# A change to a kernel

A Trainium2 kernel in raw Bass. Each change is traced through the code before it is run; then its result is given, and at the end why.

## The inputs

From the reference program:

~~~python
D_MODEL = 1024
BATCH = 1
SEQ = 512
DEPTH = 1
DEC_BATCH = 8
DEC_SEQ = 4
PAST_LEN = 1024
PAGE_SIZE = 128
D_A = D_MODEL // 2
G_A = 4
C_G = D_A // G_A
CHUNK = 128
HEAD_DIM = 64
H_G = 8
GROUPS = ((128, 1), (512, 4), (2048, 16))
N_GROUPS = 3
N_HEADS_B = H_G * N_GROUPS
D_QKV = N_HEADS_B * HEAD_DIM
D_B_OUT = H_G * HEAD_DIM
N_KEYS = 129
SUB_BLOCK = 128
ROT_DIM = HEAD_DIM // 4
ROPE_THETA = 500000.0
D_FF = 4 * D_MODEL
D_PLE = 256
D_IN = 2 * D_A + 3 * D_QKV + 2 * D_MODEL
EPS = 1e-6
NEG = -1e30
kernel_name = "gated_gmlp_dilated_attn_decoder_step"
_drawn_inputs = setup_inputs
def setup_inputs(seed: int = 0) -> dict:
    key = jax.random.key(seed)
    ks = jax.random.split(key, 32)
    f32 = jnp.float32
    def nrm(k, shape, scale=1.0):
        return jax.random.normal(k, shape, f32) * scale
    def gain(k, shape):
        return 1.0 + 0.05 * jax.random.normal(k, shape, f32)
    out = {
        "x_prompt": nrm(ks[0], (BATCH, SEQ, D_MODEL)),
        "x_sample": nrm(ks[1], (DEC_BATCH, DEC_SEQ, D_MODEL)),
        "p_prompt": nrm(ks[2], (DEPTH, BATCH, SEQ, D_PLE)),
        "p_sample": nrm(ks[3], (DEPTH, DEC_BATCH, DEC_SEQ, D_PLE)),
        "cache_kv_w128": nrm(ks[4], (DEPTH, DEC_BATCH, 2, min(GROUPS[0][0], PAST_LEN), H_G, HEAD_DIM)),
        "cache_kv_w512": nrm(ks[5], (DEPTH, DEC_BATCH, 2, min(GROUPS[1][0], PAST_LEN), H_G, HEAD_DIM)),
        "cache_kv_w2048": nrm(ks[6], (DEPTH, DEC_BATCH, 2, min(GROUPS[2][0], PAST_LEN), H_G, HEAD_DIM)),
        "g_mix": gain(ks[7], (DEPTH, D_MODEL)),
        "w_in": nrm(ks[8], (DEPTH, D_MODEL, D_IN), D_MODEL ** -0.5),
        "g_v": gain(ks[9], (DEPTH, D_A)),
        "w_s": nrm(ks[10], (DEPTH, G_A, CHUNK, CHUNK), CHUNK ** -0.5),
        "b_s": 1.0 + 0.1 * nrm(ks[11], (DEPTH, G_A, CHUNK)),
        "g_q": gain(ks[12], (DEPTH, HEAD_DIM)),
        "g_k": gain(ks[13], (DEPTH, HEAD_DIM)),
        "w_oa": nrm(ks[14], (DEPTH, D_A, D_MODEL), D_A ** -0.5),
        "w_ob": nrm(ks[15], (DEPTH, D_B_OUT, D_MODEL), D_B_OUT ** -0.5),
        "w_o": nrm(ks[16], (DEPTH, D_MODEL, D_MODEL), D_MODEL ** -0.5),
        "g_ffn": gain(ks[17], (DEPTH, D_MODEL)),
        "w_ff1": nrm(ks[18], (DEPTH, D_MODEL, D_FF), D_MODEL ** -0.5),
        "w_ff2": nrm(ks[19], (DEPTH, D_FF, D_MODEL), D_FF ** -0.5),
        "g_ple": gain(ks[20], (DEPTH, D_MODEL)),
        "w_ple_gate": nrm(ks[21], (DEPTH, D_MODEL, D_MODEL), D_MODEL ** -0.5),
        "w_ple_proj": nrm(ks[22], (DEPTH, D_PLE, D_MODEL), D_PLE ** -0.5),
    }
    return out
def setup_inputs(seed=0):
    import zlib
    import numpy as np
    out = dict(_drawn_inputs(seed))
    spreads = {}
    factors = {'g_q': 8.0, 'g_ple': 23.658}
    for name, (base, spread) in spreads.items():
        noise = np.random.default_rng([zlib.crc32(name.encode()), seed]).standard_normal(out[name].shape)
        drawn = base * np.exp(spread * noise) if base else spread * noise
        out[name] = __import__('jax').numpy.asarray(drawn.astype(out[name].dtype))
    for name, factor in factors.items():
        out[name] = (out[name] * factor).astype(out[name].dtype)
    return out
~~~

## The kernel

This version passes the check below. Parts that the changes do not touch are left out, as marked.

~~~python
import numpy as np
import concourse.bass as bass
from concourse import mybir
from contextlib import ExitStack
F32, F32R, BF16 = mybir.dt.float32, mybir.dt.float32r, mybir.dt.bfloat16
ALU, ACT, AX = mybir.AluOpType, mybir.ActivationFunctionType, mybir.AxisListType
D, SEQ, NB, T = 1024, 512, 8, 4
NS = NB * T
NT = SEQ + NS
HALF = NT // 2
H, HD, NG = 8, 64, 3
WIN = (128, 512, 1024)
QKV = H * NG * HD
DA, DPLE, DFF = 512, 256, 4096
KD = D // 128
# ... lines 16 to 26 left out
P_FF = len(PANELS)
# ... lines 28 to 33 left out
U_FF = len(UNITS)
NFF = 4
FF_PANELS, FF_UNITS = 8, 16
P_PG, U_PG = P_FF + NFF * FF_PANELS, U_FF + NFF * FF_UNITS
# ... lines 38 to 53 left out
def zc(u):
    return sum(STAGED[:u + 1]) + max(0, u + 1 - U_FF)
# ... lines 56 to 149 left out
TINDEX = {}
# ... lines 151 to 185 left out
        TINDEX[job] = n
# ... lines 187 to 211 left out
def build(nc, t):
    ctx = ExitStack()
    with ctx:
# ... lines 215 to 224 left out
        A_X = A_O + KD * NT * 4
        A_R = A_F + 4096 + 8192
# ... lines 227 to 247 left out
        proj = sb("proj", [128, KD, NT], F32, A_QK1)
# ... lines 249 to 266 left out
        xT = sb("xT", [128, KD, NT], F32, A_X)
# ... lines 268 to 274 left out
        xn = sb("xn", [128, 4, D], F32, A_R)
        xs = sb("xs", [NS, D], F32, A_R + 16384)
# ... lines 277 to 288 left out
        A_K = at
        identb = sb("identb", [128, 128], BF16, A_K)
        masks = sb("masks", [128, 5, 128], BF16, A_K + 256)
        ident = sb("ident", [128, 128], F32, A_K + 1792)
# ... lines 293 to 307 left out
        st = sb("st", [128, 2, 32], F32, A_K + 4192)
# ... lines 309 to 323 left out
        gm = pb("gm", [128, 4, 512])
        psT = pb("psT", [128, 2, 512])
        psSO = pb("psSO", [128, 2, 512])
        psS, psO = psSO[:, 0], psSO[:, 1]
        def sem(name):
            return ctx.enter_context(nc.semaphore(name))
# ... lines 330 to 342 left out
        t_ready, t_out, s_ready, max_ready = sem("t_ready"), sem("t_out"), sem("s_ready"), sem("max_ready")
# ... lines 344 to 351 left out
        smp_masked, smp_exp, smp_den = sem("smp_masked"), sem("smp_exp"), sem("smp_den")
        top_row, top_all, top_exp, den_all, acc_ready = sem("top_row"), sem("top_all"), sem("top_exp"), sem("den_all"), sem("acc_ready")
        va_sq, va_rstd, va_done, va_stored = sem("va_sq"), sem("va_rstd"), sem("va_done"), sem("va_stored")
        mix_done, ab_hi, ab_lo = sem("mix_done"), sem("ab_hi"), sem("ab_lo")
# ... lines 356 to 362 stand in the diff
        x2_in, p_in = sem("x2_in"), sem("p_in")
        x_gained, xc_summed, xc_hi_done, xc_lo_done = sem("x_gained"), sem("xc_summed"), sem("xc_hi_done"), sem("xc_lo_done")
        w_summed, part_out = sem("w_summed"), sem("part_out")
        half_ready, half_z, half_x = sem("half_ready"), sem("half_z"), sem("half_x")
        xsq, ss_done, hid_hi, hid_lo = sem("xsq"), sem("ss_done"), sem("hid_hi"), sem("hid_lo")
        n_sum, n_ms, n_pow, n_diag, gate_tanh = (sem("n_sum"), sem("n_ms"), sem("n_pow"), sem("n_diag"), sem("gate_tanh"))
        zeroed, y_nat, y_stored = sem("zeroed"), sem("y_nat"), sem("y_stored")
# ... lines 370 to 451 left out
        def _(sp):
# ... lines 453 to 482 left out
            for a in range(2):
                sp.dma_start(xn[:, a], t["x_prompt"][128 * a:128 * a + 128]).then_inc(x_tile_in[a], 16)
            sp.dma_start(ident[:], t["c_ident"]).then_inc(ident_in, 16)
            load_panel(0)
            for a in range(2, 4):
                sp.dma_start(xn[:, a], t["x_prompt"][128 * a:128 * a + 128]).then_inc(x_tile_in[a], 16)
            sp.dma_start(xs[:], t["x_sample"]).then_inc(x_tile_in[4], 16)
# ... lines 490 to 493 left out
            for s in range(SLOTS):
# ... lines 495 to 534 left out
                if s == 60:
                    sp.dma_start(gv_b[:], t["g_v"].partition_broadcast(128)).then_inc(gates_in, 16)
                    sp.dma_start(bs_b[:], t["b_s"].partition_broadcast(128)).then_inc(gates_in, 16)
                if s == 86:
                    sp.wait_ge(values_used, kind_count(NCH - 1))
                    sp.dma_start(xn[:], t["x_prompt"].rearrange("(b p) d -> p b d", p=128)).then_inc(x2_in, 16)
                    sp.dma_start(xs[:], t["x_sample"]).then_inc(x2_in, 16)
                if s == 89:
                    sp.wait_ge(t_ready, TINDEX[("sb",)] + 1)
                    sp.dma_start(pn[:], t["p_prompt"].rearrange("(b p) d -> p b d", p=128)).then_inc(p_in, 16)
                    sp.dma_start(pns[:], t["p_sample"]).then_inc(p_in, 16)
            for p in range(P_FF, P_PG + 4):
# ... lines 547 to 552 stand in the diff
                    sp.wait_ge(t_out, TINDEX[("y", m1 - 1)] + 1)
                    sp.dma_start(t["y_prompt"].rearrange("(b p) d -> p b d", p=128)[:, :, cols], xn[:, :, cols]).then_inc(y_stored, 16)
            sp.wait_ge(cache_copied, 16 * (64 + 32 + 16))
            for x in range(3):
                sp.wait_ge(fin_stored[x], FIN_STORES[x])
            for g in range(NG):
                wait_values(sp, g)
# ... lines 560 to 566 stand in the diff
            def link(ins):
                steps[0] += 1
                ins.then_inc(act_step, 1)
                act.wait_ge(act_step, steps[0])
# ... lines 571 to 606 left out
            def squares_hi(p, m):
                j, uu = divmod(2 * (p - P_FF) + m, FF_UNITS)
                act.wait_ge(z_used, j * FF_UNITS + zc(U_FF) + uu)
# ... lines 610 to 627 left out
            def evacuate(u):
                p, kind, g, i, sub = UNITS[u]
                act.wait_ge(unit_ready, u + 1)
                if kind in NATURAL:
                    rows = 128 if sub < 2 else NS
# ... lines 633 to 638 left out
                if kind in ("k", "q", "va"):
                    r = stage_slot(u)
                    if sub == 2:
                        nc.scalar.copy(sq[0:NS, r, 256:512], gm[NS:2 * NS, u % 3, 0:256]).then_inc(lo_rows, 1)
# ... lines 643 to 653 left out
                elif kind == "v":
# ... lines 655 to 660 left out
                    else:
                        nc.scalar.copy(Sn[0:NS], gm[NS:2 * NS, u % 3, 0:256]).then_inc(lo_rows, 1)
                    if sub < 2:
                        act.wait_ge(unit_out, u + 1)
                    cols = slice(256 * i, 256 * i + 256)
# ... lines 666 to 672 left out
                elif kind in ("ga", "gb"):
                    if kind == "ga":
# ... lines 675 to 679 left out
                        if m == 4:
                            act.wait_ge(z_used, zc(UNIT["oa", 3]))
                        out = tha[:, m % 4]
                    else:
                        m = 2 * i + sub
                        if m == 0:
                            act.wait_ge(b_ready, 1)
                            act.wait_ge(t_ready, TINDEX[("bt", 3)] + 1)
                        out = thb[:, m]
                    nc.scalar.activation(two(out), src, ACT.Tanh, scale=0.5).then_inc(unit_out, 1)
                elif kind == "pj":
                    if sub == 0:
                        act.wait_ge(h_lo_done, HP)
                    nc.scalar.copy(two(proj[:, sub]), src).then_inc(unit_out, 1)
# ... lines 694 to 701 left out
            def gelu_tanh_of(u):
# ... lines 703 to 705 left out
                rows, n = (128, NT) if kind == "u" else (128, 512) if sub < 2 else (NS, 256)
                nc.scalar.activation(sq[0:rows, r, 0:n], sq[0:rows, r, 0:n], ACT.Tanh, scale=GELU_B).then_inc(gelu_tanh, 1)
# ... lines 708 to 715 left out
            def merged_hi(m):
                act.wait_ge(z_used, zc(UNIT["ob", m]))
                nc.scalar.mul(h_hi[:, m], mA[:, m], 0.5).then_inc(h_hi_done, 1)
            def square_x(m, n, zu):
# ... lines 720 to 722 left out
                nc.scalar.activation(sq[:, m % 2], xT[:, m], ACT.Square).then_inc(xsq, 1)
            def gained_hi(n, m, zu):
# ... lines 725 to 727 left out
                nc.scalar.activation(h_hi[:, m], xT[:, m], ACT.Copy, scale=gcol[:, n + 1, m:m + 1]).then_inc(h_hi_done, 1)
            def take_transposes(job):
                n = TINDEX[job]
                act.wait_ge(t_ready, n + 1)
                src = psT[:, n % 2]
                kind = job[0]
                if kind == "qk":
# ... lines 735 to 745 left out
                    if qk == "k":
                        act.wait_ge(fin_ready, kqn(u) + 1)
                        f = fin[:, sub]
                        cols = slice(256 * i, 256 * i + 256)
                        done = fin_stored[sub]
# ... lines 751 to 768 left out
                elif kind == "ds":
                    nc.scalar.copy(sm[:, 6], src[:, 0:H]).then_inc(t_out, 1)
                elif kind == "sb":
                    v = src[:, 0:4 * NS].rearrange("p (c n) -> p c n", c=4)
                    nc.scalar.copy(x2_hi[:, 4:8, SEQ:NT], v).then_inc(ab_hi, 1)
                    nc.scalar.copy(sq[:, 0, 0:4 * NS], src[:, 0:4 * NS]).then_inc(t_out, 1)
                elif kind == "mix":
                    g = job[1]
                    act.wait_ge(z_used, zc(UNIT["u", 3]))
                    if g >= 1:
                        act.wait_ge(mix_done, g)
                    nc.scalar.copy(sq[:, (g + 1) % 2, 0:SEQ], src).then_inc(t_out, 1)
                elif kind == "mixs":
                    act.wait_ge(z_used, zc(UNIT["u", 3]))
                    nc.scalar.copy(sq[:, 0, 0:4 * NS], src[:, 0:4 * NS]).then_inc(t_out, 1)
                elif kind == "bt":
# ... lines 785 to 788 left out
                    nc.scalar.copy(sq[:, c % 2, 0:SEQ], src).then_inc(t_out, 1)
                elif kind == "x":
                    k = job[1]
                    nc.scalar.copy(xT[:, k, 0:SEQ], src).then_inc(t_out, 1)
                elif kind == "xs":
                    nc.scalar.copy(xT[:, :, SEQ:NT], src[:, 0:KD * NS].rearrange("p (k n) -> p k n", k=KD)).then_inc(t_out, 1)
                elif kind == "p":
                    k = job[1]
                    act.wait_ge(z_used, zc(UNIT["ob", 7]))
                    nc.scalar.copy(pT_hi[:, k, 0:SEQ], src).then_inc(h_hi_done, 1)
                    nc.scalar.copy(sqf[:, k, 0:SEQ], src).then_inc(t_out, 1)
                elif kind == "ps":
                    act.wait_ge(h_lo_done, HP + 2)
                    v = src[:, 0:2 * NS].rearrange("p (k n) -> p k n", k=2)
                    nc.scalar.copy(pT_hi[:, :, SEQ:NT], v).then_inc(h_hi_done, 1)
                    nc.scalar.copy(sqf[:, 0, 0:2 * NS].rearrange("p (k n) -> p k n", k=2), v).then_inc(t_out, 1)
            def take_output(j):
                g, hd, pair = PIECES[j]
                O = (O_blk, O1, O2)[g]
                act.wait_ge(pv_ready, j + 1)
                if j == 24:
                    act.wait_ge(o_moved, 256)
                    act.wait_ge(t_ready, TINDEX[("ws",)] + 1)
# ... lines 812 to 816 left out
                nc.scalar.copy(dst, psO[:, 0:W * n].rearrange("p (a d) -> p a d", d=W)).then_inc(o_out, 1)
            def store_sample_heads(u):
# ... lines 819 to 821 left out
                cols = slice(256 * i, 256 * i + 256)
                dst = t[f"kvs{g}"][:, 0, WIN[g] - T:WIN[g], cols] if qk == "k" else q_rows[g, :, cols]
                act.dma_start(dst, fs).then_inc(fin_stored[2], 16)
            def square_tile(a):
                rows = 128 if a < 4 else NS
                act.wait_ge(x_tile_in[a], 16)
                src = xn[:, a] if a < 4 else xs[:]
                nc.scalar.activation(junk[0:rows], src, ACT.Square, accum_out=st[0:rows, 0, a:a + 1]).then_inc(x_sq, 1)
                act.wait_ge(x_sq, a + 1)
            def tile_half_hi(a, half):
                act.wait_ge(xt_ready, 2 * a + half + 1)
                nc.scalar.copy(h_hi[:, 4 * half:4 * half + 4, 128 * a:128 * a + 128],
                               x_bank(a, half).rearrange("p (k n) -> p k n", k=4)).then_inc(h_hi_done, 1)
# ... lines 835 to 861 left out
            nc.scalar.copy(h_hi[:, :, SEQ:NT], v).then_inc(h_hi_done, KD - 2)
            for s in range(SLOTS):
# ... lines 864 to 898 left out
                for job in SJOBS.get(s, []):
                    j = job[1]
                    g_, hd, pair = PIECES[j]
                    O = (O_blk, O1, O2)[g_]
                    act.wait_ge(max_ready, j + 1)
                    if j >= 2:
                        act.wait_ge(t_ready, TINDEX[("pt", j - 2)] + 1)
# ... lines 906 to 918 left out
                if s == 62:
                    act.wait_ge(t_ready, TINDEX[("qk", UNIT["k", (2, 1, 1)])] + 1)
                    act.wait_ge(fin_stored[0], FIN_STORES[0])
                    act.wait_ge(fin_stored[1], FIN_STORES[1])
                    act.wait_ge(z_used, zc(59))
                    for a in range(5):
                        src = va[:, a] if a < 4 else vas
                        rows = slice(0, 128) if a < 4 else slice(NG * NS, 128)
                        nc.scalar.activation(fin[rows, 0], src, ACT.Square, accum_out=st[rows, 1, a:a + 1]).then_inc(va_sq, 1)
# ... lines 928 to 937 left out
                    for g_ in range(4):
                        act.wait_ge(mix_done, g_ + 2)
                        nc.scalar.copy(x2_hi[:, g_], uT[:, g_]).then_inc(ab_hi, 1)
# ... lines 941 to 953 stand in the diff
                act.wait_ge(z_used, j * FF_UNITS + (zc(U_FF) + uu) - 2)
                r = (zc(U_FF) - 1 + uu) % 2
                nc.scalar.activation(z[:, r].rearrange("p (n c) -> p n c", n=2), banks(u)[:, :, 0:HALF], ACT.Relu).then_inc(unit_out, 1)
# ... lines 957 to 963 left out
            def gain_x(k):
                if k == 0:
                    act.wait_ge(unit_ready, READY[U_FF - 1])
                    act.wait_ge(z_used, zc(UNIT["wo", 7]))
                nc.scalar.activation(x_gain[k // 4][:, k % 4], xT[:, k], ACT.Copy, scale=gcol[:, 1, k:k + 1]).then_inc(x_gained, 1)
# ... lines 969 to 974 left out
            def hidden_panel(p):
# ... lines 976 to 1010 left out
                for sub in range(2):
# ... lines 1012 to 1020 left out
                    if j == NFF - 1:
                        m = 2 * q + sub - 8
                        square_x(m, KD + m, j * FF_UNITS + (zc(U_FF) + 8 + m))
                        gained_hi(1, m, j * FF_UNITS + (zc(U_FF) + 8 + m))
            for p in range(P_FF, P_PG):
                hidden_panel(p)
            for i in range(4):
# ... lines 1028 to 1030 left out
                for sub in range(2):
                    u = U_PG + 2 * i + sub
                    m = 2 * i + sub
                    r = (zc(u) - 1) % 2
                    if m == KD - 1:
                        for half in range(2):
                            act.wait_ge(half_z, half + 1)
                            cols = slice(half * HALF, (half + 1) * HALF)
                            nc.scalar.activation(z[:, r, cols], z[:, r, cols], ACT.Tanh, scale=0.5).then_inc(gate_tanh, 1)
                    else:
                        act.wait_ge(unit_out, u + 1)
# ... lines 1042 to 1048 stand in the diff
                kind, what = STEPS[s][n]
                if kind == "transposes":
                    transposes(what)
                elif kind == "scores":
# ... lines 1053 to 1055 left out
            def between(u, g, groups):
# ... lines 1057 to 1060 left out
                if u == U_PG and g == 4:
                    norm_sum(1)
                if u == U_PG + 1 and g == 2:
                    norm_spread(1)
                if 0 < u < SLOTS and u != UNIT["wo", 0]:
                    n_steps = len(STEPS[u - 1])
                    for n in range(n_steps):
                        at = groups - 1 if STEPS[u - 1][n] == ("transposes", ("m1",)) else max(1, (n + 1) * groups // (n_steps + 1))
# ... lines 1069 to 1133 left out
            def unit(u):
# ... lines 1135 to 1137 left out
                else:
                    b2 = gm[:, 2 * (u % 2):2 * (u % 2) + 2]
# ... lines 1140 to 1156 left out
                        last = block_unit(r, n, 128 * sub, 2, b2, pT_hi, pT_lo, split=split)
            def t_bank(job):
                n = TINDEX[job]
                if n >= 2:
# ... lines 1161 to 1167 stand in the diff
                    for k in range(KD):
                        last = nc.tensor.transpose(gm[:, 3, NS * k:NS * k + NS], xs[:, 128 * k:128 * k + 128], ident[0:NS, 0:NS])
# ... lines 1170 to 1175 stand in the diff
                        last.then_inc(xt_ready, 1)
            def transposes(job):
                kind = job[0]
                out = t_bank(job)
                tr = nc.tensor.transpose
                if kind == "x":
# ... lines 1182 to 1184 left out
                    for a in range(4):
                        last = tr(out[:, 128 * a:128 * a + 128], xn[:, a, 128 * k:128 * k + 128], ident[:])
                elif kind == "xs":
                    for k in range(KD):
                        last = tr(out[:, NS * k:NS * k + NS], xs[:, 128 * k:128 * k + 128], ident[0:NS, 0:NS])
                elif kind == "p":
                    pe.wait_ge(p_in, 32)
                    k = job[1]
                    for a in range(4):
                        last = tr(out[:, 128 * a:128 * a + 128], pn[:, a, 128 * k:128 * k + 128], ident[:])
                elif kind == "ps":
                    for k in range(2):
                        last = tr(out[:, NS * k:NS * k + NS], pns[:, 128 * k:128 * k + 128], ident[0:NS, 0:NS])
# ... lines 1198 to 1231 left out
                elif kind == "mix":
                    g = job[1]
                    pe.wait_ge(va_done, 5)
                    pe.wait_ge(t_out, TINDEX[("ws",)] + 1)
# ... lines 1236 to 1247 left out
                last.then_inc(t_ready, 1)
            def scores(job):
# ... lines 1250 to 1252 left out
                if j in (0, 16, 24):
                    pe.wait_ge(t_out, TINDEX[("qk", UNIT["k", (g, 1, 1)])] + 1)
# ... lines 1255 to 1260 left out
                if g:
                    blocks = [(128 * a, slice(128 * a, 128 * a + 128), slice(128 * a, 128 * a + 128)) for a in range(4)]
                else:
                    blocks = []
# ... lines 1265 to 1269 left out
                for at, qs, ks in blocks:
                    for jj in both:
                        hd = PIECES[jj][1]
                        rows, c = slice(64 * (hd % 2), 64 * (hd % 2) + 64), hd // 2
# ... lines 1274 to 1277 left out
            def values(j):
                g, hd, pair = PIECES[j]
                pe.wait_ge(t_out, TINDEX[("pt", j)] + 1)
# ... lines 1281 to 1291 left out
                else:
                    for x in range(2):
                        b = 2 * pair + x
                        ys = [y for y in range(2) if b - 1 + y >= 0]
                        for y in ys:
                            o = 256 * x + 128 * y
                            last = nc.tensor.matmul(psO[:, W * x:W * x + W], PT[:, j % 2, o:o + 128], V[0][:, b - 1 + y, hd],
                                                    start=y == ys[0], stop=y == ys[-1])
                last.then_inc(pv_ready, 1)
            def norm_sum(n):
                pe.wait_ge(ss_done, KD * (n + 1))
                for a in range(4):
                    nc.tensor.matmul(psO[:, a:a + 1], ss[:, 128 * a:128 * a + 128], ones[:, 0:1], start=True, stop=True)
                nc.tensor.matmul(psO[0:NS, 4:5], ss[:, SEQ:NT], ones[:, 0:1], start=True, stop=True).then_inc(n_sum, 1)
            def norm_spread(n):
                pe.wait_ge(n_diag, n + 1)
                nc.tensor.matmul(psS[:], ones[:], sqf[:, 0, 0:SEQ], start=True, stop=True)
                nc.tensor.matmul(psO[:, 0:NS], ones[0:NS, :], sqf[0:NS, 0, SEQ:NT], start=True, stop=True).then_inc(n_sum, 1)
            def y_transposes(m):
                if m < KD - 1:
                    pe.wait_ge(z_used, zc(U_PG + m))
# ... lines 1313 to 1324 stand in the diff
            pe.wait_ge(zeroed, 1)
            busy(3)
            pe.wait_ge(g_row_in, 16)
# ... lines 1328 to 1334 stand in the diff
            for s in range(SLOTS):
                if s == UNIT["wo", 0]:
                    for n in range(len(STEPS[s - 1])):
                        small_step(s - 1, n)
# ... lines 1339 to 1348 left out
            def product(p, name, bank, w, x, start):
                for k in range(4):
                    for wx, xx in ((0, 0), (0, 1), (1, 0)):
                        last = nc.tensor.matmul(bank[:, 0:HALF], w[wx][:, k], x[xx][:, k], start=start and k == 0 and wx == xx,
                                                stop=k == 3 and wx == 1, skip_group_check=True)
# ... lines 1354 to 1419 left out
            for i in range(4):
                r = weights_in(P_PG + i)
                for sub in range(2):
                    u = U_PG + 2 * i + sub
# ... lines 1424 to 1426 left out
                    if m == KD - 1:
                        unit_by_halves(r, banks(u))
                    else:
# ... lines 1430 to 1436 stand in the diff
            vec = nc.vector
            def link(ins):
                steps[0] += 1
                ins.then_inc(dve_step, 1)
                dve.wait_ge(dve_step, steps[0])
            def split_lo(pp, r):
                for hh in range(2):
                    dve.wait_ge(w_hi_done, pp * 2 + (hh + 1))
                    cols = slice(hh * 1024, hh * 1024 + 1024)
                    vec.tensor_tensor(w_lo[:, r, cols], w_raw[:, hh], w_hi[:, r, cols].bitcast(F32),
                                      ALU.subtract).then_inc(w_lo_done, 1)
            def half_lo(pp, hh):
                cols = slice(hh * 1024, hh * 1024 + 1024)
                dve.wait_ge(w_hi_done, pp * 2 + (hh + 1))
                vec.tensor_tensor(w_lo[:, pp % 2, cols], w_raw[:, hh], w_hi[:, pp % 2, cols].bitcast(F32),
# ... lines 1452 to 1462 left out
            def add_blocks(p, n):
# ... lines 1464 to 1469 left out
                vec.tensor_tensor(out, out, other, ALU.add).then_inc(w_summed, 1)
            def add_parts(p, m):
# ... lines 1472 to 1478 left out
                else:
                    dve.wait_ge(z_used, j * FF_UNITS + zc(U_FF) - 1)
                vec.tensor_tensor(z[:, m].rearrange("p (n c) -> p n c", n=2), banks(u)[:, :, 0:HALF],
                                  sq[:, m].rearrange("p (n c) -> p n c", n=2), ALU.add).then_inc(unit_out, 1)
# ... lines 1483 to 1486 left out
            def squares_lo(p, m):
                j, uu = divmod(2 * (p - P_FF) + m, FF_UNITS)
                dve.wait_ge(z_used, j * FF_UNITS + (zc(U_FF) + uu))
# ... lines 1490 to 1516 left out
            def rotate_heads(u):
                _, qk, g, i, sub = UNITS[u]
                rows, nt = shape_kq(u)
# ... lines 1520 to 1524 left out
                if n >= 3:
                    prev = [x for x in range(u) if UNITS[x][1] in ("k", "q") and kqn(x) == n - 3][0]
                    if UNITS[prev][4] < 2:
                        dve.wait_ge(t_ready, TINDEX[("qk", prev)] + 1)
# ... lines 1529 to 1534 left out
                dve.wait_ge(z_used, zc(u))
# ... lines 1536 to 1546 left out
            def scale_heads(u):
                rows, nt = shape_kq(u)
# ... lines 1549 to 1552 left out
                vec.tensor_tensor(f, f, bc(st[heads_rows(u), a, c:c + 4 * nt], 2, HD), ALU.mult).then_inc(fin_ready, 1)
            def join_samples(u):
# ... lines 1555 to 1561 left out
                vec.tensor_tensor(dst, gm[0:NS, u % 3, 0:256], lo, ALU.add).then_inc(unit_out, 1)
# ... lines 1563 to 1565 left out
            def gelu_inner(u):
                rows, n = gelu_shape(u)
# ... lines 1568 to 1570 left out
                vec.scalar_tensor_tensor(out=sq[0:rows, r, 0:n], in0=sq[0:rows, r, 0:n], scalar=1.0, in1=z[0:rows, r, 0:n],
                                         op0=ALU.add, op1=ALU.mult).then_inc(gelu_arg, 1)
            def gelu_outer(u):
                _, kind, g, i, sub = UNITS[u]
                rows, n = gelu_shape(u)
# ... lines 1576 to 1586 left out
                vec.scalar_tensor_tensor(out=dst, in0=th, scalar=1.0, in1=zz, op0=ALU.add, op1=ALU.mult).then_inc(z_used, 1)
            def take_scores(job):
# ... lines 1589 to 1591 left out
                O = (O_blk, O1, O2)[g]
                if j == 24:
                    dve.wait_ge(o_moved, 256)
                    dve.wait_ge(t_ready, TINDEX[("ws",)] + 1)
# ... lines 1596 to 1602 left out
            def take_keys(n):
# ... lines 1604 to 1608 left out
                vec.tensor_reduce(sc[:, j:j + nk], heads(c), AX.X, ALU.add).then_inc(keys_used, 1)
# ... lines 1610 to 1637 left out
            def take_values(n):
# ... lines 1639 to 1645 left out
                else:
                    link(out)
                    dve.wait_ge(values_used, kind_count(n) - 1)
                    vec.tensor_tensor(acc[:, 0:nk], acc[:, 0:nk], c, ALU.add).then_inc(values_used, 1)
            def flat(O):
                return O[:].rearrange("p a h d -> p (a h) d")
            def add_to_x(m, zslot):
                vec.tensor_tensor(xT[:, m], xT[:, m], z[:, zslot], ALU.add).then_inc(z_used, 1)
            def norm_mean(n):
                dve.wait_ge(n_sum, 2 * n + 1)
                link(vec.tensor_scalar(st[:, 0, 16:20], psO[:, 0:4], 1.0 / D, EPS, ALU.mult, ALU.add))
                vec.tensor_scalar(st[0:NS, 0, 20:21], psO[0:NS, 4:5], 1.0 / D, EPS, ALU.mult, ALU.add).then_inc(n_ms, 1)
            def norm_diagonals(n):
# ... lines 1659 to 1661 left out
                vec.tensor_scalar(sqf[0:NS, 0, SEQ:NT], ident[0:NS, 0:NS], st[0:NS, 0, 20:21], None, ALU.mult).then_inc(n_diag, 1)
            def norm_rows(n):
                dve.wait_ge(n_sum, 2 * n + 2)
                link(vec.tensor_copy(rb[:, 0:SEQ], psS[:]))
                link(vec.tensor_copy(rb[:, SEQ:NT], psO[:, 0:NS]))
                if n == 0:
                    link(vec.tensor_tensor(rb[:], rb[:], rb[:], ALU.mult))
            def gained_lo(n, m):
                dve.wait_ge(h_hi_done, 3 * KD + 3 + n * KD + m + 1)
                vec.scalar_tensor_tensor(out=h_lo[:, m], in0=xT[:, m], scalar=gcol[:, n + 1, m:m + 1], in1=h_hi[:, m].bitcast(F32),
# ... lines 1672 to 1680 left out
                    dve.wait_ge(ab_hi, gg + 1)
                    dve.wait_ge(mix_done, gg + 2)
                    vec.tensor_tensor(x2_lo[:, gg], uT[:, gg], x2_hi[:, gg].bitcast(F32), ALU.subtract).then_inc(ab_lo, 1)
            def scale_tile(a):
# ... lines 1685 to 1692 stand in the diff
                vec.tensor_tensor(h_lo[at], x_bank(a, half).rearrange("p (k n) -> p k n", k=4), h_hi[at].bitcast(F32),
                                  ALU.subtract).then_inc(h_lo_done, 1)
            def first_lo(x):
                dve.wait_ge(w_hi_done if x % 2 else first_hi_done, x // 2 + 1)
                cols = slice(512 * x, 512 * x + 512)
                vec.tensor_tensor(w_lo[:, 0, cols], w_raw[:, x // 2, 512 * (x % 2):512 * (x % 2) + 512], w_hi[:, 0, cols].bitcast(F32),
                                  ALU.subtract).then_inc(w_lo_done if x % 2 else first_lo_done, 1)
            def tile_lo(a):
                for half in range(2):
                    tile_half_lo(a, half)
# ... lines 1703 to 1722 left out
            vec.tensor_tensor(h_lo[:, :, SEQ:NT], v, h_hi[:, :, SEQ:NT].bitcast(F32), ALU.subtract).then_inc(h_lo_done, 1)
            for s in range(SLOTS):
# ... lines 1725 to 1737 left out
                if s == 63:
                    dve.wait_ge(va_rstd, 1)
                    dve.wait_ge(gates_in, 16 * 2)
# ... lines 1741 to 1745 left out
                if s == 64:
                    dve.wait_ge(o_out, 32)
                    m0, m1, m2 = (flat(O)[:, :, 65] for O in (O0, O1, O2))
# ... lines 1749 to 1755 left out
                if s == 65:
                    dve.wait_ge(t_out, TINDEX[("mixs",)] + 1)
                    v = sq[:, 0, 0:4 * NS].rearrange("p (g b t) -> p g b t", g=4, b=NB)
                    link(vec.tensor_tensor(v, v, bc(bs_b[:, :, 0:T], 2, NB), ALU.add))
                    vec.scalar_tensor_tensor(out=uT[:, :, SEQ:NT], in0=sq[:, 0, 0:4 * NS].rearrange("p (g n) -> p g n", g=4),
                                             scalar=0.5, in1=uT[:, :, SEQ:NT], op0=ALU.mult, op1=ALU.mult).then_inc(mix_done, 1)
                    for gg in range(4):
                        dve.wait_ge(t_out, TINDEX[("mix", gg)] + 1)
# ... lines 1764 to 1782 left out
                if s in (77, 78):
                    for c in range(2 * (s - 77), 2 * (s - 77) + 2):
                        dve.wait_ge(t_out, TINDEX[("bt", c)] + 1)
# ... lines 1786 to 1789 left out
                if s == KEYS_END[2] + 2:
                    dve.wait_ge(t_out, TINDEX[("m1",)] + 1)
# ... lines 1792 to 1795 left out
                if s == KEYS_END[2] + 4:
                    dve.wait_ge(t_out, TINDEX[("m2",)] + 1)
# ... lines 1798 to 1801 left out
                if s == VALUES_END + 1:
                    dve.wait_ge(t_out, TINDEX[("ds",)] + 1)
# ... lines 1804 to 1809 left out
                if s == VALUES_END + 3:
                    dve.wait_ge(t_out, TINDEX[("sb",)] + 1)
                    vec.tensor_tensor(x2_lo[:, 4:8, SEQ:NT], sq[:, 0, 0:4 * NS].rearrange("p (c n) -> p c n", c=4),
                                      x2_hi[:, 4:8, SEQ:NT].bitcast(F32), ALU.subtract).then_inc(ab_lo, 1)
# ... lines 1814 to 1832 left out
                if kind == "ob":
# ... lines 1834 to 1836 left out
                    dve.wait_ge(z_used, zc(s) - 1)
                    vec.tensor_tensor(mA[:, m], mA[:, m], z[:, r], ALU.add).then_inc(z_used, 1)
                if kind == "wo":
                    m, r = 2 * i + sub, (zc(s) - 1) % 2
                    if m == 0:
                        dve.wait_ge(t_out, TINDEX[("xs",)] + 1)
                    dve.wait_ge(unit_out, s + 1)
                    add_to_x(m, r)
                if s in (97, 98):
                    k = s - 97
                    dve.wait_ge(t_out, TINDEX[("p", k)] + 1)
                    dve.wait_ge(h_hi_done, 3 * KD + k + 1)
                    vec.tensor_tensor(pT_lo[:, k, 0:SEQ], sqf[:, k, 0:SEQ], pT_hi[:, k, 0:SEQ].bitcast(F32), ALU.subtract).then_inc(h_lo_done, 1)
                if s == 99:
                    dve.wait_ge(t_out, TINDEX[("ps",)] + 1)
                    dve.wait_ge(h_hi_done, 3 * KD + 3)
                    vec.tensor_tensor(pT_lo[:, :, SEQ:NT], sqf[:, 0, 0:2 * NS].rearrange("p (k n) -> p k n", k=2),
                                      pT_hi[:, :, SEQ:NT].bitcast(F32), ALU.subtract).then_inc(h_lo_done, 1)
# ... lines 1855 to 1879 left out
            def hidden_unit(j, uu):
                dve.wait_ge(z_used, j * FF_UNITS + (zc(U_FF) + uu))
                dve.wait_ge(hid_hi, j * KD + (uu + 1))
                vec.tensor_tensor(x2_lo[:, uu], sqf[:, uu % 2], x2_hi[:, uu].bitcast(F32), ALU.subtract).then_inc(hid_lo, 1)
            def hidden_panel(p):
# ... lines 1885 to 1927 left out
                for sub in range(2):
# ... lines 1929 to 1942 left out
                    else:
# ... lines 1944 to 1946 left out
                        add_to_x(uu - 8, (zc(U_FF) - 1 + uu) % 2)
# ... lines 1948 to 1957 left out
            def finish_block(m):
                u = U_PG + m
                r = (zc(u) - 1) % 2
                dve.wait_ge(gate_tanh, m + 1)
                link(vec.scalar_tensor_tensor(out=z[:, r], in0=z[:, r], scalar=1.0, in1=proj[:, m], op0=ALU.add, op1=ALU.mult))
                vec.scalar_tensor_tensor(out=xT[:, m], in0=z[:, r], scalar=0.5, in1=xT[:, m], op0=ALU.mult, op1=ALU.add).then_inc(z_used, 1)
            def finish_half(half):
                m, u = KD - 1, U_PG + KD - 1
                r = (zc(u) - 1) % 2
                cols = slice(half * HALF, (half + 1) * HALF)
# ... lines 1968 to 1977 stand in the diff
                    pair_lo(P_PG + m // 2 + 1, 0, 0)
                    pair_lo(P_PG + m // 2 + 1, 1, 1)
                if m >= 2:
                    dve.wait_ge(z_used, zc(u) - 2)
# ... lines 1982 to 1987 stand in the diff
            vec.tensor_copy(xs[:, 128 * KD - 128:128 * KD], psO[0:NS, 0:128]).then_inc(y_nat, 1)
        @block.gpsimd
        def _(pool):
            steps = [0]
            gp = nc.gpsimd
            def link(ins):
                steps[0] += 1
                ins.then_inc(pool_step, 1)
                pool.wait_ge(pool_step, steps[0])
# ... lines 1997 to 2002 left out
            for a in range(5):
                pool.wait_ge(x_sq, a + 1)
                v = st[0:128 if a < 4 else NS, 0, a:a + 1]
                link(gp.tensor_scalar(v, v, 1.0 / D, EPS, ALU.mult, ALU.add))
# ... lines 2007 to 2029 left out
            def add_square(m, n):
# ... lines 2031 to 2036 left out
                else:
                    pool.wait_ge(ss_done, n)
                    gp.tensor_tensor(ss[:], ss[:], sq[:, m % 2], ALU.add).then_inc(ss_done, 1)
            def norm_inverse(n):
                pool.wait_ge(n_ms, n + 1)
                link(inverse_root(st[:, 0, 16:20]))
                inverse_root(st[0:NS, 0, 20:21]).then_inc(n_pow, 1)
            for s in range(SLOTS):
                p, kind, g, i, sub = UNITS[s]
                if s >= 1 and UNITS[s - 1][1] == "v" and UNITS[s - 1][4] == 2:
                    _, _, vg, vi, _ = UNITS[s - 1]
                    pool.wait_ge(unit_out, s)
                    cols = slice(256 * vi, 256 * vi + 256)
                    pool.dma_start(t[f"kvs{vg}"][:, 1, WIN[vg] - T:WIN[vg], cols],
                                   vn[NS * vg:NS * vg + NS, cols]).then_inc(vn_stored[vg], 16)
# ... lines 2052 to 2071 left out
                if s == 56:
                    pool.wait_ge(t_out, TINDEX[("ws",)] + 1)
# ... lines 2074 to 2107 left out
def constants():
# ... lines 2109 to 2112 left out
    before = np.where(k >= q, zero, no)
# ... lines 2114 to 2128 left out
    half = HD // 8
    inv = (np.float32(500000.0) ** (-np.arange(half, dtype=np.float32) * np.float32(2.0) / np.float32(2 * half))).astype(np.float32)
    rot = np.zeros((128, 5, 2, 16), np.float32)
    for a in range(5):
        rows = np.arange(128)
# ... lines 2134 to 2182 left out
~~~

## The check

Each version is built for the chip and then run in the instruction-level simulator with its race detector on. The run must end, and the outputs must be finite and agree with the reference within bounds. A version can fail by a data race, a semaphore race, a deadlock, NaN or inf, wrong values, a read of memory that it has not written, or a refusal by the build. The simulator fills memory that was never written with NaN and refuses most reads of bytes that still belong to an earlier tile.

## Change 1, to the kernel above

~~~diff
--- before.py
+++ after.py
@@ -356,7 +356,7 @@
         al_arg, al_exp, b_ready = sem("al_arg"), sem("al_exp"), sem("b_ready")
         ws_in, ws_done, ws_rows = sem("ws_in"), sem("ws_done"), sem("ws_rows")
         ident_in, g_row_in, g_spread, x_tile_in = sem("ident_in"), sem("g_row_in"), sem("g_spread"), [sem(f"x_tile_in{a}") for a in range(5)]
-        gates_in = sem("gates_in")
+        gates_in, x_half, y_half, y_first, y_based = sem("gates_in"), sem("x_half"), sem("y_half"), sem("y_first"), sem("y_based")
         const_in, const2_in, x_sq, x_rstd, x_scaled = sem("const_in"), sem("const2_in"), sem("x_sq"), sem("x_rstd"), sem("x_scaled")
         xt_ready = sem("xt_ready")
         h_hi_done, h_lo_done = sem("h_hi_done"), sem("h_lo_done")
@@ -547,6 +547,9 @@
                 load_panel(p)
             for m0, m1 in ((0, 4), (4, 7), (7, 8)):
                 cols = slice(128 * m0, 128 * m1)
+                if m1 == KD:
+                    sp.wait_ge(y_first, 1)
+                    sp.dma_start(t["y_prompt"].rearrange("(b p) d -> p b d", p=128)[:, 0:2, cols], xn[:, 0:2, cols]).then_inc(y_stored, 16)
                 sp.wait_ge(y_nat, m1)
                 sp.dma_start(t["y_sample"][:, cols], xs[:, cols]).then_inc(y_stored, 16)
                 if m1 < KD:
@@ -560,7 +563,7 @@
             for g in range(NG):
                 sp.wait_ge(vn_stored[g], 16 * 2)
             sp.wait_ge(va_stored, 16 * 2)
-            sp.wait_ge(y_stored, 16 * 6)
+            sp.wait_ge(y_stored, 16 * 7)
         @block.scalar
         def _(act):
             steps = [0]
@@ -941,13 +944,17 @@
             def take_y(m):
                 n = TINDEX[("y", m)]
                 act.wait_ge(t_ready, n + 1)
-                if m < KD - 1:
-                    nc.scalar.copy(xs[:, 128 * m:128 * m + 128], psO[0:NS, 0:128]).then_inc(y_nat, 1)
+                nc.scalar.copy(xs[:, 128 * m:128 * m + 128], psO[0:NS, 0:128]).then_inc(y_nat, 1)
                 nc.scalar.copy(xn[:, :, 128 * m:128 * m + 128], psT[:, n % 2].rearrange("p (a n) -> p a n", a=4)).then_inc(t_out, 1)
-                if m == KD - 1:
-                    act.wait_ge(t_out, n + 1)
-                    act.dma_start(t["y_prompt"].rearrange("(b p) d -> p b d", p=128)[:, :, 128 * m:128 * m + 128],
-                                  xn[:, :, 128 * m:128 * m + 128]).then_inc(y_stored, 16)
+            def take_last():
+                m = KD - 1
+                n, cols = TINDEX[("y", m)], slice(128 * m, 128 * m + 128)
+                act.wait_ge(y_half, 1)
+                nc.scalar.copy(xn[:, 0:2, cols], psT[:, n % 2, 0:256].rearrange("p (a n) -> p a n", a=2)).then_inc(y_first, 1)
+                act.wait_ge(t_ready, n + 1)
+                nc.scalar.copy(xn[:, 2:4, cols], psT[:, (n + 1) % 2, 256:512].rearrange("p (a n) -> p a n", a=2)).then_inc(t_out, 1)
+                act.wait_ge(t_out, n + 1)
+                act.dma_start(t["y_prompt"].rearrange("(b p) d -> p b d", p=128)[:, 2:4, cols], xn[:, 2:4, cols]).then_inc(y_stored, 16)
             def hidden_unit(j, uu):
                 u = U_FF + j * FF_UNITS + uu
                 act.wait_ge(unit_ready, READY[u])
@@ -1042,7 +1049,7 @@
                         nc.scalar.activation(z[:, r], z[:, r], ACT.Tanh, scale=0.5).then_inc(gate_tanh, 1)
                     if m >= 1:
                         take_y(m - 1)
-            take_y(KD - 1)
+            take_last()
         @block.tensor
         def _(pe):
             def small_step(s, n):
@@ -1161,7 +1168,8 @@
                     pe.wait_ge(t_out, n - 1)
                 return psT[:, n % 2]
             def x_transposes(a):
-                pe.wait_ge(x_scaled, a + 1)
+                if a >= 2:
+                    pe.wait_ge(x_scaled, a + 1)
                 if a in (2, 3):
                     pe.wait_ge(h_lo_done, 4 if a == 2 else 2)
                 if a == 4:
@@ -1170,6 +1178,8 @@
                     last.then_inc(xt_ready, 1)
                 else:
                     for half in range(2):
+                        if a < 2:
+                            pe.wait_ge(x_scaled if half else x_half, a + 1)
                         for k in range(4):
                             c = 128 * (4 * half + k)
                             last = nc.tensor.transpose(x_bank(a, half)[:, 128 * k:128 * k + 128], xn[:, a, c:c + 128], ident[:])
@@ -1313,12 +1323,30 @@
                 n = TINDEX[("y", m)]
                 pe.wait_ge(t_out, n - 1)
                 for a in range(4):
-                    if m == KD - 1 and a % 2 == 0:
-                        pe.wait_ge(half_x, a // 2 + 1)
                     nc.tensor.transpose(psT[:, n % 2, 128 * a:128 * a + 128], xT[:, m, 128 * a:128 * a + 128], ident[:])
                 if m >= 1:
                     pe.wait_ge(y_nat, m)
                 nc.tensor.transpose(psO[0:NS, 0:128], xT[:, m, SEQ:NT], ident[:]).then_inc(t_ready, 1)
+            def last_sums():
+                m = KD - 1
+                n, r = TINDEX[("y", m)], (zc(U_PG + m) - 1) % 2
+                pe.wait_ge(t_out, n)
+                pe.wait_ge(y_based, 1)
+                pe.wait_ge(y_nat, m)
+                for half in range(2):
+                    blocks = [(psT[:, (n + half) % 2, 128 * a:128 * a + 128], slice(128 * a, 128 * a + 128)) for a in (2 * half, 2 * half + 1)]
+                    if half:
+                        blocks.insert(0, (psO[0:NS, 0:128], slice(SEQ, NT)))
+                    early = blocks[:-1]
+                    for out, cols in early:
+                        nc.tensor.matmul(out, xT[:, m, cols], ident[:], start=True, stop=False)
+                    pe.wait_ge(half_x, half + 1)
+                    for out, cols in early:
+                        nc.tensor.matmul(out, z[:, r, cols], ident[:], start=False, stop=True)
+                    out, cols = blocks[-1]
+                    nc.tensor.matmul(out, xT[:, m, cols], ident[:], start=True, stop=False)
+                    last = nc.tensor.matmul(out, z[:, r, cols], ident[:], start=False, stop=True)
+                    last.then_inc(t_ready if half else y_half, 1)
             def busy(n):
                 for _ in range(n):
                     nc.tensor.matmul(gm[:, 0, 0:128], ones[:], ones[:], start=True, stop=True)
@@ -1328,7 +1356,7 @@
             for half in range(2):
                 row = slice(64 * half, 64 * half + 1)
                 nc.tensor.matmul(gm[:, 2 + half, :], ones[row], g_row[row], start=True, stop=True).then_inc(g_spread, 1)
-            busy(4)
+            busy(2)
             pe.wait_ge(ident_in, 16)
             x_transposes(0)
             x_transposes(1)
@@ -1430,7 +1458,7 @@
                         block_unit(r, 256, 128 * sub, KD, banks(u), h_hi, h_lo, 0, wk, u)
                     if m >= 1:
                         y_transposes(m - 1)
-            y_transposes(KD - 1)
+            last_sums()
         @block.vector
         def _(dve):
             steps = [0]
@@ -1685,8 +1713,14 @@
                 rows = 128 if a < 4 else NS
                 v = xn[:, a] if a < 4 else xs[:]
                 dve.wait_ge(x_rstd, a + 1)
-                vec.scalar_tensor_tensor(out=v, in0=v, scalar=st[0:rows, 0, a:a + 1], in1=gm[0:rows, 2:4].rearrange("p a n -> p (a n)"),
-                                         op0=ALU.mult, op1=ALU.mult).then_inc(x_scaled, 1)
+                if a < 2:
+                    for half, done in ((0, x_half), (1, x_scaled)):
+                        h = v[:, 512 * half:512 * half + 512]
+                        vec.scalar_tensor_tensor(out=h, in0=h, scalar=st[0:rows, 0, a:a + 1], in1=gm[0:rows, 2 + half],
+                                                 op0=ALU.mult, op1=ALU.mult).then_inc(done, 1)
+                else:
+                    vec.scalar_tensor_tensor(out=v, in0=v, scalar=st[0:rows, 0, a:a + 1], in1=gm[0:rows, 2:4].rearrange("p a n -> p (a n)"),
+                                             op0=ALU.mult, op1=ALU.mult).then_inc(x_scaled, 1)
             def tile_half_lo(a, half):
                 dve.wait_ge(h_hi_done, 2 * a + half + 1)
                 at = (slice(None), slice(4 * half, 4 * half + 4), slice(128 * a, 128 * a + 128))
@@ -1968,10 +2002,8 @@
                 dve.wait_ge(half_ready, half + 1)
                 vec.tensor_tensor(z[:, r, cols], banks(u)[:, half, 0:HALF], rb[:, cols], ALU.mult).then_inc(half_z, 1)
                 dve.wait_ge(gate_tanh, KD + half)
-                link(vec.scalar_tensor_tensor(out=z[:, r, cols], in0=z[:, r, cols], scalar=1.0, in1=proj[:, m, cols], op0=ALU.add,
-                                              op1=ALU.mult))
-                vec.scalar_tensor_tensor(out=xT[:, m, cols], in0=z[:, r, cols], scalar=0.5, in1=xT[:, m, cols], op0=ALU.mult,
-                                         op1=ALU.add).then_inc(half_x, 1)
+                vec.scalar_tensor_tensor(out=z[:, r, cols], in0=z[:, r, cols], scalar=0.5, in1=proj[:, m, cols], op0=ALU.mult,
+                                         op1=ALU.mult).then_inc(half_x, 1)
             for m in range(KD):
                 u = U_PG + m
                 if m in (2, 4):
@@ -1982,6 +2014,8 @@
                 if m < KD - 1:
                     scaled_unit(u, (zc(u) - 1) % 2)
                     finish_block(m)
+            vec.scalar_tensor_tensor(out=xT[:, KD - 1], in0=proj[:, KD - 1], scalar=0.5, in1=xT[:, KD - 1], op0=ALU.mult,
+                                     op1=ALU.add).then_inc(y_based, 1)
             for half in range(2):
                 finish_half(half)
             dve.wait_ge(t_ready, TINDEX[("y", KD - 1)] + 1)
~~~

### Trace

1. The hunks in diff order.
 - Semaphores: `x_half, y_half, y_first, y_based` join `gates_in`; five names, five `sem(...)` calls.
 - SP: at `m1 == KD` it waits `y_first` 1 and stores `xn[:, 0:2, 896:1024]`; the final `y_stored` goes from 16*6 to 16*7.
 - ACT: `take_y` loses its m = 7 branch; the new `take_last` copies two psT banks and stores blocks 2 and 3.
 - PE start: `x_transposes` waits per half for a < 2; `busy(4)` becomes `busy(2)`.
 - PE end: `last_sums` replaces `y_transposes(7)`, using matmuls against `ident` into psT and psO.
 - DVE start: `scale_tile` splits tiles 0 and 1 into 512-column halves.
 - DVE end: `finish_half` now leaves 0.5·tanh·proj in z; a new op puts 0.5·proj + x in `xT[:, 7]` and increments `y_based`.

2. Store counts. SP makes three `y_sample` stores, two `y_prompt` stores for m1 = 4 and 7, and one new half store. ACT makes one. Seven DMAs at 16 each give 112 = 16*7. The two new stores cover row blocks 0:2 and 2:4, so their DRAM bytes are disjoint.

3. Does SP block something the rest needs? It waits `y_first`, which ACT raises after `y_half`, which PE raises. None of those waits on an SP action after the panel loads. It then waits `y_nat` 8: seven ACT copies plus the final DVE copy. Since DVE's increment comes after `t_ready` n+1, it cannot be counted into PE's earlier wait for 7.

4. The split scaling. `h = v[:, 512*half:...]` is [128, 512], and `in1=gm[0:rows, 2 + half]` is [128, 512]. `g_spread` fills `gm[:, 2 + half, :]` from gain row 64*half, so half 0 gets gains 0..511 as before. For a = 0, `x_half` reaches 1 and then `x_scaled` 1; for a = 1 both reach 2. PE's half 0 reads columns 0..511 after `x_half` a+1, and half 1 reads 512..1023 after `x_scaled` a+1. Tiles 2 to 4 each still raise `x_scaled` once.

5. Can the earlier PE write hit a bank that DVE is still reading, gm bank 2 or 3? `x_bank` is left out. However, tiles 2, 3 and 4 are scaled afterwards from `gm[0:rows, 2:4]`, and the gains are written there only once. A tile 0 or 1 transpose into those banks would have destroyed them in the passing version, so those tiles lie elsewhere. Only tile 4 is printed with `gm[:, 3, ...]`, behind `x_scaled` 5. The early start adds no same-bank pair with the gain reads.

6. The removed `busy` repetitions write only `gm[:, 0, 0:128]` with warm-up products and carry no increment. No waits leave with them.

7. The algebra of the last block. Before: x + 0.5·(tanh + 1)·proj. Now `xT` holds x + 0.5·proj, z holds tanh·0.5·proj, and PE adds their transposes. A matmul is lhsT.T @ rhs, so `xT[:, m, cols]` against `ident` gives the transposed block. Each 128-wide product fits its [128,128] output; the sample one has 32 stationary columns and fits psO[0:32, 0:128]. The sums agree.

8. Was a needed DVE wait lost with the removed `link`? The remaining scaling reads z after `gate_tanh` KD+half. ACT gives seven increments for m = 0..6, then two, so 8 and 9 identify the two tanh halves. That tanh waited `half_z`, so DVE's own earlier z write is finished. The second dependent op on z is gone, so no read-after-write there remains without a wait.

9. Is `xT[:, 7]` free to be overwritten at `y_based`? Its last ACT reads are `square_x` and `gained_hi`. The norm chain through `ss_done` and `n_sum` covers the square, and `gained_lo` waits `h_hi_done`. `add_to_x` raised `z_used`, and DVE later waits `z_used` at `zc(u) - 2`. The projection was copied by ACT before the gate tanhs, and DVE has waited for `gate_tanh` 7 by then; ACT is strict FIFO in the Trainium skill's PSUM page. PE reads only after `pe.wait_ge(y_based, 1)`.

10. Column halves: HALF = 272. `half_x` 1 covers 0..271, and half 0 reads z at 0..255. Half 1 reads 256..543, including 256..271 from half 0, after `half_x` 2. While PE reads 0..255, DVE and ACT write only 272..543. No overlap.

11. PSUM reuse. With n the index of ("y", 7), half 0 writes bank n%2 and half 1 writes (n+1)%2, the bank of job n-1, ("y", 6). Is that one evacuated? `pe.wait_ge(t_out, n)` requires jobs 0..n-1 taken, while the old transpose asked only n-1. The stricter wait protects the second bank. psO is protected by `y_nat` 7, raised by `take_y(6)`.

12. Accumulation flags. The Trainium skill's PSUM page says a `first_mm` write clears the written bits of a whole bank on the quadrants it touches, so two open groups there would break. Half 0: `early` is block 0; it starts, waits, adds z and stops; only then does block 1 start. Half 1: `early` is psO and block 2, in different banks; both finish before block 3 starts. Clearing bits leaves block 0 and block 2 data intact. No open group loses its sum.

13. ACT reads psT[n%2, 0:256] after `y_half`, while PE moves to psT[(n+1)%2] and psO: different banks. It reads 256:512 of the other bank after `t_ready` n+1, where a = 2, 3 wrote. DVE reads psO after the same value; matmuls complete in program order, so the increment on block 3 covers psO.

14. Could the stricter `t_out` n close a cycle? PE runs `unit_by_halves` for m = 7, then `y_transposes(6)`, needing `z_used` from `finish_block(6)`. DVE goes on to `y_based` and both halves, needing `half_ready` and tanh. ACT does both tanhs, then `take_y(6)`, raising `t_out` to n. PE then enters `last_sums`. Nothing in that chain needs `last_sums`.

15. Operands: `xT` and `ident` are printed F32 in SBUF. The declaration of z is left out; its uses carry no `.bitcast(F32)`, unlike `h_hi`, which fits F32. ACT's DMA of `xn[:, 2:4]` follows its own `act.wait_ge(t_out, n + 1)`.

16. Weighing: no printed line shows a fault. The riskiest access is the half 1 write into the bank that ("y", 6) used, closed by `pe.wait_ge(t_out, n)`; next is the pair of groups per bank, closed by `early = blocks[:-1]`. The residual doubt is the hidden `x_bank` and z declarations. The forecast is a pass.

Verdict before the run: it passes the check (chance of passing: 88 in 100).

### Result

The version passed the check. It also gave the right result on a Trainium2 chip.

## Why change 1 passed

A near version failed with a data race:

~~~text
PsumBankConflict: PSUM bank conflict (core 0): Activation READ(psT) and the earlier PE WRITE(psT) both use PSUM bank 5, partitions 0-31, and nothing orders them: the earlier instruction is PE instruction #8012 and engine Activation is only synchronized with PE instructions through #8007.
Prior Instruction I-11981 :  PE Matmult out=[dt.float32@psT_set+896:[[1024, 128], [1, 128]]] in=[dt.float32@ident_108_set:[[128, 128], [1, 128]], dt.float32@z_54_set+928:[[1088, 128], [1, 128]]] start_tensor_calc=False stop_tensor_calc=True tile_size=(128, 128) tile_position=(0, 0) 
[cut]
~~~

From that version to this one:

~~~diff
--- before.py
+++ after.py
@@ -953,5 +953,5 @@
                 nc.scalar.copy(xn[:, 0:2, cols], psT[:, n % 2, 0:256].rearrange("p (a n) -> p a n", a=2)).then_inc(y_first, 1)
                 act.wait_ge(t_ready, n + 1)
-                nc.scalar.copy(xn[:, 2:4, cols], psT[:, n % 2, 256:512].rearrange("p (a n) -> p a n", a=2)).then_inc(t_out, 1)
+                nc.scalar.copy(xn[:, 2:4, cols], psT[:, (n + 1) % 2, 256:512].rearrange("p (a n) -> p a n", a=2)).then_inc(t_out, 1)
                 act.wait_ge(t_out, n + 1)
                 act.dma_start(t["y_prompt"].rearrange("(b p) d -> p b d", p=128)[:, 2:4, cols], xn[:, 2:4, cols]).then_inc(y_stored, 16)
@@ -1331,16 +1331,20 @@
                 m = KD - 1
                 n, r = TINDEX[("y", m)], (zc(U_PG + m) - 1) % 2
-                pe.wait_ge(t_out, n - 1)
+                pe.wait_ge(t_out, n)
                 pe.wait_ge(y_based, 1)
                 pe.wait_ge(y_nat, m)
                 for half in range(2):
-                    blocks = [(psT[:, n % 2, 128 * a:128 * a + 128], slice(128 * a, 128 * a + 128)) for a in (2 * half, 2 * half + 1)]
+                    blocks = [(psT[:, (n + half) % 2, 128 * a:128 * a + 128], slice(128 * a, 128 * a + 128)) for a in (2 * half, 2 * half + 1)]
                     if half:
-                        blocks.append((psO[0:NS, 0:128], slice(SEQ, NT)))
-                    for out, cols in blocks:
-                        nc.tensor.matmul(out, xT[:, m, cols], ident[:], start=True, stop=False, skip_group_check=True)
+                        blocks.insert(0, (psO[0:NS, 0:128], slice(SEQ, NT)))
+                    early = blocks[:-1]
+                    for out, cols in early:
+                        nc.tensor.matmul(out, xT[:, m, cols], ident[:], start=True, stop=False)
                     pe.wait_ge(half_x, half + 1)
-                    for out, cols in blocks:
-                        last = nc.tensor.matmul(out, z[:, r, cols], ident[:], start=False, stop=True, skip_group_check=True)
+                    for out, cols in early:
+                        nc.tensor.matmul(out, z[:, r, cols], ident[:], start=False, stop=True)
+                    out, cols = blocks[-1]
+                    nc.tensor.matmul(out, xT[:, m, cols], ident[:], start=True, stop=False)
+                    last = nc.tensor.matmul(out, z[:, r, cols], ident[:], start=False, stop=True)
                     last.then_inc(t_ready if half else y_half, 1)
             def busy(n):
~~~

The last output block could most easily have broken in PSUM. ACT copies blocks 0 and 1 after `y_half`, while PE already works on blocks 2 and 3. The passing version gives each half its own bank through `psT[:, (n + half) % 2, ...]`, and ACT's second copy reads `psT[:, (n + 1) % 2, 256:512]`. The second bank last held job ("y", 6), so `pe.wait_ge(t_out, n)` makes PE wait until that job is copied out.

The near version put both halves in `psT[:, n % 2, ...]`. After raising `y_half`, PE went on to the half 1 products in that same bank. The message shows an ACT read of psT against a PE matmul from z into psT, both in bank 5, with ACT synchronized only through #8007 and the write being #8012. The read is likely the `y_first` copy, since the later copy waits for `t_ready`. Disjoint columns do not help: the Trainium skill's PSUM page says that two engines in one bank and quadrant collide at any address. The rule comes from that page and from the message.

Within a bank, `early = blocks[:-1]` finishes one group before the next starts, so no start clears an open group's bits.

The trace in hindsight. The forecast was right. Step 13 decided it: ACT reads one psT bank while PE writes the other and psO. Step 11 closed the reuse of the second bank with `pe.wait_ge(t_out, n)`, and step 12 closed the accumulation bits. Step 9 rested partly on left-out lines about the `ss_done` and `h_hi_done` chains, step 5 on the hidden `x_bank`, and step 15 on the hidden declaration of z. The simulator pass and the right result on the chip settle those doubts for the run made.

To carry over. When a PSUM evacuation is split so that one engine reads the first part while TensorE fills the next, check that the parts lie in different banks, that the added bank's previous reader has been waited for, and that no start falls inside an open group of the same bank and quadrant.
